# A change to a kernel

A Trainium2 kernel in raw Bass. Each change is traced through the code before it is run; then its result is given, and at the end why.

## The inputs

From the reference program:

~~~python
D_MODEL = 1024
BATCH = 1
SEQ = 2048
DEPTH = 1
ATTN_HEADS = 8
ATTN_KV_HEADS = 2
ATTN_HEAD_DIM = 64
ATTN_GROUP = ATTN_HEADS // ATTN_KV_HEADS
WINDOW = 128
ATTN_BLOCK = 128
ROT_DIM = ATTN_HEAD_DIM // 4
ROPE_THETA = 500000.0
ATTN_Q_WIDTH = ATTN_HEADS * ATTN_HEAD_DIM
ATTN_KV_WIDTH = ATTN_KV_HEADS * ATTN_HEAD_DIM
DN_HEADS = 4
DN_KEY_DIM = 128
DN_VAL_DIM = 128
DN_CONV = 4
DN_CHUNK = 64
DN_K_WIDTH = DN_HEADS * DN_KEY_DIM
DN_V_WIDTH = DN_HEADS * DN_VAL_DIM
DN_CONV_DIM = 2 * DN_K_WIDTH + DN_V_WIDTH
MIX_WIDTH = ATTN_Q_WIDTH + DN_V_WIDTH
FFN_HIDDEN = ((-(-8 * D_MODEL // 3) + 255) // 256) * 256
NORM_EPS = 1e-6
IN_SPLIT_SIZES = (ATTN_Q_WIDTH, ATTN_KV_WIDTH, ATTN_KV_WIDTH, DN_CONV_DIM,
                  DN_HEADS, DN_HEADS, DN_V_WIDTH, D_MODEL, D_MODEL)
IN_WIDTH = sum(IN_SPLIT_SIZES)
kernel_name = "hybrid_swa_sink_gdn_swiglu_adaln"
F32 = jnp.float32
_drawn_inputs = setup_inputs
def setup_inputs(seed: int = 0) -> dict:
    key = jax.random.key(seed)
    ks = jax.random.split(key, 24)
    D = D_MODEL
    def nrm(k, shape, fan_in):
        return jax.random.normal(k, shape, F32) * (fan_in ** -0.5)
    def gain(k, shape):
        return 1.0 + 0.02 * jax.random.normal(k, shape, F32)
    x = jax.random.normal(ks[0], (BATCH, SEQ, D), F32)
    c = jax.random.normal(ks[1], (BATCH, D), F32)
    offset = jax.random.randint(ks[2], (BATCH, 1), 0, 4096, dtype=jnp.int32)
    positions = offset + jnp.arange(SEQ, dtype=jnp.int32)[None, :]
    dt = jnp.exp(jax.random.uniform(ks[13], (DEPTH, DN_HEADS), F32,
                                    jnp.log(0.001), jnp.log(0.1)))
    return {
        "x": x,
        "c": c,
        "positions": positions,
        "ada_w": nrm(ks[3], (DEPTH, D, 6 * D), D),
        "ada_b": 0.01 * jax.random.normal(ks[4], (DEPTH, 6 * D), F32),
        "norm1_g": gain(ks[5], (DEPTH, D)),
        "w_in": nrm(ks[6], (DEPTH, D, IN_WIDTH), D),
        "conv_w": nrm(ks[7], (DEPTH, DN_CONV, 1, DN_CONV_DIM), DN_CONV),
        "q_norm_g": gain(ks[8], (DEPTH, ATTN_HEAD_DIM)),
        "k_norm_g": gain(ks[9], (DEPTH, ATTN_HEAD_DIM)),
        "sinks": 0.5 * jax.random.normal(ks[10], (DEPTH, ATTN_HEADS), F32),
        "a_log": jnp.log(jax.random.uniform(ks[11], (DEPTH, DN_HEADS), F32, 1.0, 16.0)),
        "dt_bias": dt + jnp.log(-jnp.expm1(-dt)),
        "dn_norm_g": gain(ks[12], (DEPTH, DN_VAL_DIM)),
        "w_branch": nrm(ks[14], (DEPTH, MIX_WIDTH, D), ATTN_Q_WIDTH),
        "w_out": nrm(ks[15], (DEPTH, D, D), D),
        "norm2_g": gain(ks[16], (DEPTH, D)),
        "w_gate_up": nrm(ks[17], (DEPTH, D, 2 * FFN_HIDDEN), D),
        "w_down": nrm(ks[18], (DEPTH, FFN_HIDDEN, D), FFN_HIDDEN),
    }
def setup_inputs(seed=0):
    import zlib
    import numpy as np
    out = dict(_drawn_inputs(seed))
    spreads = {}
    factors = {'ada_b': 3.852,
     'norm1_g': 6.297,
     'q_norm_g': 36.043,
     'k_norm_g': 33.046,
     'sinks': 200.0,
     'dn_norm_g': 22.564,
     'norm2_g': 15.323}
    for name, (base, spread) in spreads.items():
        noise = np.random.default_rng([zlib.crc32(name.encode()), seed]).standard_normal(out[name].shape)
        drawn = base * np.exp(spread * noise) if base else spread * noise
        out[name] = __import__('jax').numpy.asarray(drawn.astype(out[name].dtype))
    for name, factor in factors.items():
        out[name] = (out[name] * factor).astype(out[name].dtype)
    return out
~~~

## The kernel

This version passes the check below. Parts that the changes do not touch are left out, as marked.

~~~python
import concourse.bass as bass
from concourse import mybir
import numpy as np
P = 128
D = 1024
SEQ = 2048
HEADS, KV_HEADS, HEAD_DIM = 8, 2, 64
GROUP = HEADS // KV_HEADS
ROT = HEAD_DIM // 4
THETA = 500000.0
DN_HEADS, DN_DIM, TAPS = 4, 128, 4
FFN = 2816
# ... lines 13 to 16 left out
NT = BLK // P
# ... lines 18 to 24 left out
BASE = 32
NBASE = P // BASE
NC = NT * DN_HEADS
GROUPS = P // 32
GCK = 32 + NC
# ... lines 30 to 78 left out
    for first, count in FFN_GROUPS:
# ... lines 80 to 98 left out
        for _, count in FFN_GROUPS:
# ... lines 100 to 107 left out
    for _, kind in UNITS:
# ... lines 109 to 117 left out
ADA_PIECE = (2, 0, 3, 1) + tuple(range(4, 12))
# ... lines 119 to 125 left out
    def __init__(self, sem, per, before=0):
        self.sem, self.per, self.before = sem, per, before
    def at(self, b, n):
        return b * self.per + (self.before + n)
def layer_program(nc, x, cond, pos, ada_w, ada_bc, g1, g2, qkg, sinks, a_log, dt_bias, conv_w,
                  dn_g, w_ba_cols, wstream, out):
    fp32, fp32r, i8, i32 = mybir.dt.float32, mybir.dt.float32r, mybir.dt.int8, mybir.dt.int32
    ALU, ACT, AX = mybir.AluOpType, mybir.ActivationFunctionType, mybir.AxisListType
# ... lines 134 to 136 left out
    def at(name, shape, dt, offset):
        t = nc.alloc_sbuf_tensor_at(name, shape, dt, offset=offset)
        return t, offset + -(-int(np.prod(shape[1:])) * size[dt] // 32) * 32
    def sb(name, shape, dt=fp32):
        t, top[0] = at(name, shape, dt, top[0])
        return t
# ... lines 143 to 177 left out
    gc_diag, _ = at("gc_diag", [GCK, DN_HEADS, P], fp32r, o)
    zone5 = top[0]
    HW = [P, DN_HEADS, P]
    place_t = zone5 + 20480
    place_d = zone5 + 18432
    place_s = zone5 + 22528
# ... lines 184 to 190 left out
    st_nt, st_at, st_kd, st_vr = [
        [at(f"st_{n}{k}", HW, fp32, zone5 + (4 * k + i) * 2048)[0] for k in range(2)]
        for i, n in enumerate(("nt", "at", "kd", "vr"))]
    t_E, o = at("t_E", HW, fp32, zone5 + 16384)
    t_dT, o = at("t_dT", HW, fp32, o)
    t_sq, _ = at("t_sq", [P, 2 * DN_HEADS, P], fp32, place_s)
    lc_nt, lc_t, lc_u = [
        [at(f"lc_{n}{k}", HW, fp32, zone5 + (3 * k + i) * 2048)[0] for k in range(2)]
        for i, n in enumerate(("nt", "t", "u"))]
    lc_at, o = at("lc_at", HW, fp32, zone5 + 12288)
    lc_kd, o = at("lc_kd", HW, fp32, o)
    lc_r, o = at("lc_r", HW, fp32, o)
# ... lines 203 to 211 stand in the diff
    ada_buf += [at("ada_buf4", [P, KD, 512], fp32, zone5)[0]]
    nf, o = at("nf", [P, 2, BLK], fp32, o)
    hs = []
    for k in range(2):
# ... lines 216 to 221 left out
    br_a, q = at("br_a", [P, BLK], fp32, zone5 + 20480)
# ... lines 223 to 227 left out
    top[0] = max(mix_end, o)
    ident = sb("ident", [P, P])
    tri = sb("tri", [P, P])
    gtm = sb("gtm", [P, P])
# ... lines 232 to 237 stand in the diff
    rows_of = sb("rows_of", [GCK, NT, P], fp32r)
    g_wide = sb("g_wide", [P, GCK])
    above = sb("above", [P, P], fp32r)
    m_prev = sb("m_prev", [P, P], i8)
# ... lines 242 to 252 left out
    state = sb("state", HW)
# ... lines 254 to 276 left out
    NPOS = SEQ // P
    pos_i, o = at("pos_i", [P, NPOS], i32, place_pos)
    pos_f, o = at("pos_f", [P, NPOS], fp32, o)
    ang, o = at("ang", [P, NPOS, ROT // 2], fp32, o)
    turn, o = at("turn", [P, NPOS, ROT // 2], fp32, o)
    ang_r, o = at("ang_r", [P, NPOS, ROT // 2], fp32, o)
    park_nt, park_at, park_kd, park_vr, image_t, image_u = [
        nc.dram_tensor(f"scratch_{n}", (P, NC, P), fp32, kind="Internal").ap()
        for n in ("nt", "at", "kd", "vr", "t", "u")]
    gb = nc.alloc_psum_tensor("gb", [P, 4 * 512], fp32)
    mb = nc.alloc_psum_tensor("mb", [P, 4 * 512], fp32)
    def slot(b, u):
        return (b * U_PER + u) % RING
    def bank(j):
        return gb[:, (j % 4) * 512:(j % 4) * 512 + 512]
# ... lines 292 to 301 left out
    def by_parity(ap):
        return ap.rearrange("p (a b) n -> p b a n", b=2)
    def heads_of(t):
# ... lines 305 to 310 stand in the diff
        return ap[r * n:r * n + n, :, c * n:c * n + n]
    def over_heads(ap, n=4):
        return ap.unsqueeze(2).to_broadcast([P, n, P])
    def each_head(ap, n=4):
        return ap.unsqueeze(1).to_broadcast([P, n, P])
    def sig(name, per, before=0):
        return Signal(nc.alloc_semaphore(name), per, before)
# ... lines 318 to 324 left out
    w_high = sig("w_high", U_PER)
    w_ready = sig("w_ready", U_PER, RING)
    full = sig("full", J_PER, J_PER)
    half_done = sig("half_done", HALVES, HALVES)
    a_evac, v_evac = nc.alloc_semaphore("a_evac"), nc.alloc_semaphore("v_evac")
    conv_done = sig("conv_done", DNT)
    silu_done = sig("silu_done", DNT, 2)
    n_sq, n_scaled, n_high, n_ready = [sig(f"n_{s}", 2 * KD, KD) for s in ("sq", "scaled", "high", "ready")]
    n_added = sig("n_added", 2 * (KD - 1), OPEN_ADDS)
    n_stat, n_ms, n_pow, n_spread = [sig(f"n_{s}", 2, 1) for s in ("stat", "ms", "pow", "spread")]
    x_loaded = sig("x_loaded", 64, 16)
    x1_loaded = sig("x1_loaded", 16)
    x1_out, x1_done = sig("x1_out", KD), sig("x1_done", KD)
    stored = sig("stored", 64, 64)
    ba_evac, ba_turned = sig("ba_evac", 1), sig("ba_turned", 1)
    g_exp, g_add, g_abs, g_y1, g_ln, g_ready, g_sums, g_cp, g_diff, g_all = [
        sig(f"s_g_{s}", 1) for s in ("exp", "add", "abs", "y1", "ln", "ready", "sums", "cp", "diff", "all")]
    gc_rows, gc_spread, gc_high, gc_ready = [sig(s, 1) for s in ("gc_rows", "gc_spread", "gc_high", "gc_ready")]
    at_squared, at_ssq, at_rstd, qk_ready, qk_turned, qT_ready = [
        sig(s, NT) for s in ("at_squared", "at_ssq", "at_rstd", "qk_ready", "qk_turned", "qT_ready")]
    scores, own_copied = [sig(s, 2 * NT) for s in ("scores", "own_copied")]
    maxed, exped, probs_ready = [sig(s, 2 * NT) for s in ("maxed", "exped", "probs_ready")]
    probs_turned, probsT_ready = sig("probs_turned", 2 * NT), sig("probsT_ready", 2 * NT)
    attn_out, attn_saved = sig("attn_out", NT), sig("attn_saved", NT)
    tok_turned, d_sq, d_ssq, d_root, vr_ready, kd_ready, masked, gram, decays, f_ready, q_decayed = [
        sig(s, NT) for s in ("tok_turned", "d_sq", "d_ssq", "d_root", "vr_ready", "kd_ready", "masked", "gram", "decays",
# ... lines 351 to 357 stand in the diff
    vr_loaded, ak_loaded = sig("vr_loaded", 64), sig("ak_loaded", 128)
    x_prod, x_ready, y_prod, t_merged, ks_prod, r_ready, x2_prod, x2_ready, up_prod, u_merged = [
        sig(s, NT) for s in ("x_prod", "x_ready", "y_prod", "t_merged", "ks_prod", "r_ready", "x2_prod", "x2_ready",
                             "up_prod", "u_merged")]
    z_prod, v_ready, kv_prod, s_ready = (sig("z_prod", NT), sig("v_ready", NT), sig("kv_prod", NT), sig("s_ready", NT, 1))
    o_sq, o_ssq, o_rstd, o_ready, o_turned, dn_saved = [
        sig(s, NT) for s in ("o_sq", "o_ssq", "o_rstd", "o_ready", "o_turned", "dn_saved")]
    oT_high, oT_ready = sig("oT_high", 2), sig("oT_ready", 2)
    gate_open, mg_full, mg_high, mg_ready = [sig(s, KD) for s in ("gate_open", "mg_full", "mg_high", "mg_ready")]
    hid_high, hid_ready = sig("hid_high", NFT), sig("hid_ready", NFT)
    consts_in, cond_in, pool_set, pos_in, picks_set, picks_summed, w_ba_in = [
        nc.alloc_semaphore(s) for s in ("consts_in", "cond_in", "pool_set", "pos_in", "picks_set", "picks_summed", "w_ba_in")]
    ada_in = [nc.alloc_semaphore(f"ada_in{k}") for k in range(5)]
    c_silu, ada_rows, ada_kept, ada_done, ada_prod, ada_read, ang_done, sin_done, nea_exp = [
        nc.alloc_semaphore(s) for s in ("c_silu", "ada_rows", "ada_kept", "ada_done", "ada_prod", "ada_read", "ang_done",
                                        "sin_done", "nea_exp")]
    zeroed = nc.alloc_semaphore("zeroed")
# ... lines 375 to 383 left out
    with nc.Block() as block:
        @block.sync
        def _(sp):
# ... lines 387 to 392 left out
            first_half, last_half = slice(0, 4), slice(4, 8)
# ... lines 394 to 427 left out
                sp.dma_start(dst[:], src).then_inc(consts_in, 16)
            for dst, src in ((snk, sinks), (al, a_log), (dtb, dt_bias)):
                sp.dma_start(dst[:, :], src.to_broadcast([P, src.shape[1]])).then_inc(consts_in, 16)
            def clear_images():
                sp.wait_ge(pool_set, 1)
                for t in range(NT):
                    for image in (image_t, image_u):
                        sp.dma_start(image[:, heads_of(t), :], state[:, :, :]).then_inc(zeroed, 16)
            def park(b, t):
                sp.wait_ge(f_ready.sem, f_ready.at(b, t + 1))
                for kept, staged in ((park_nt, st_nt), (park_at, st_at), (park_kd, st_kd), (park_vr, st_vr)):
                    sp.dma_start(kept[:, heads_of(t), :], staged[t % 2][:, :, :]).then_inc(parked[t % 2].sem, 16)
            def gather(b):
# ... lines 441 to 464 stand in the diff
                sp.dma_start(tile[t % 2][:, :, :], image[:, heads_of(t), :]).then_inc(tri_loaded[t % 2].sem, 16)
            def load_key_part(t):
                sp.dma_start(lc_nt[t % 2][:, :, :], park_nt[:, heads_of(t), :]).then_inc(tri_loaded[t % 2].sem, 16)
            def load_images(t):
                load_image(t, image_t, lc_t)
                load_image(t, image_u, lc_u)
            def load_values(t):
                sp.dma_start(lc_r[:, :, :], park_vr[:, heads_of(t), :]).then_inc(vr_loaded.sem, 16)
            def load_products(t):
                sp.dma_start(lc_at[:, :, :], park_at[:, heads_of(t), :]).then_inc(ak_loaded.sem, 16)
                sp.dma_start(lc_kd[:, :, :], park_kd[:, heads_of(t), :]).then_inc(ak_loaded.sem, 16)
            for b in range(NB):
                for u in range(U_PER):
# ... lines 478 to 488 left out
                    if u == U_GATE + 12:
                        sp.wait_ge(imaged_t.sem, imaged_t.at(b, 16 * NBASE))
                        sp.wait_ge(imaged_u.sem, imaged_u.at(b, 16 * NBASE))
# ... lines 492 to 508 left out
                    if b < LAST and u in (U_BRANCH + 3, U_BRANCH + 4):
                        if u == U_BRANCH + 3:
                            sp.wait_ge(kv_prod.sem, kv_prod.at(b, NT))
                        for k in (0, 2):
                            part = slice(4 * (u - U_BRANCH - 3) + k, 4 * (u - U_BRANCH - 3) + k + 2)
# ... lines 514 to 520 left out
        def _(pool):
# ... lines 522 to 577 left out
        def _(act):
# ... lines 579 to 586 left out
            def split(b, u):
# ... lines 588 to 592 left out
                act.activation(w_hi[s][:, :], w_raw[s][:, :], ACT.Copy).then_inc(w_high.sem, 1)
# ... lines 594 to 615 left out
            def keep_rows(turn):
# ... lines 617 to 619 left out
                act.activation(ada_total(turn), ada_bank(turn), ACT.Copy).then_inc(ada_kept, 1)
# ... lines 621 to 645 left out
            def channel_out(b, c):
                act.wait_ge(full.sem, full.at(b, j_dn(b, c) + 1))
                act.activation(qkv[:, c, HALO:], bank(j_dn(b, c)), ACT.Copy).then_inc(a_evac, 1)
            for b in range(NB):
# ... lines 650 to 655 left out
                act.activation(ba_sb[:, :], bank(j_ba(b)), ACT.Copy).then_inc(a_evac, 2)
                ba = mb[:, 0:NT * 8].rearrange("p (t n) -> p t n", t=NT)
                sums = mb[:, 512:512 + 32].rearrange("p (a t h) -> p a t h", a=2, t=NT)
                for c in range(DNT + 1):
# ... lines 660 to 669 left out
                    if c == 3:
                        act.wait_ge(g_add.sem, g_add.at(b, 1))
                        act.activation(g_e[:, :, :], ba[:, :, 0:4], ACT.Exp, scale=-1.0).then_inc(g_exp.sem, 1)
                        act.activation(g_l[:, :, :], g_a[:, :, :], ACT.Abs)
                        act.drain()
                        act.activation(g_c[:, :, :], g_l[:, :, :], ACT.Exp, scale=-1.0).then_inc(g_abs.sem, 1)
# ... lines 676 to 678 left out
                    if c == 9:
                        act.wait_ge(g_sums.sem, g_sums.at(b, 1))
                        act.activation(gcs[:, :, :, :], sums, ACT.Copy).then_inc(g_cp.sem, 1)
                        act.activation(g_egc[:, :, :], sums[:, 0], ACT.Exp)
                        act.activation(g_dl[:, :, :], sums[:, 1], ACT.Exp)
                    if c == 11:
# ... lines 685 to 687 left out
                        act.activation(gc_diag[:, :, :], gc_full[:, :, :], ACT.Copy).then_inc(gc_high.sem, 1)
                def token_out(c):
                    j = J_AT + 2 * c
                    act.wait_ge(full.sem, full.at(b, j + 2))
                    act.activation(proj[:, :, c * 256:c * 256 + 256], pair(j), ACT.Copy).then_inc(a_evac, 2)
# ... lines 693 to 741 left out
                def keep_qk(t):
                    act.wait_ge(qk_turned.sem, qk_turned.at(b, t + 1))
                    act.activation(qT[:, :, :], m(0), ACT.Copy)
                    act.activation(kT[t % 2][:, :], m(1)[:, 0, :], ACT.Copy).then_inc(qT_ready.sem, 1)
                def own_scores(t, g):
                    act.wait_ge(scores.sem, scores.at(b, 2 * t + g + 1))
                    act.activation(by_parity(sc[:, 4 * g:4 * g + 4, 0:P]), halves(0), ACT.Copy).then_inc(own_copied.sem, 1)
# ... lines 749 to 754 left out
                def normalise(t, g):
                    act.wait_ge(summed.sem, summed.at(b, 2 * t + g + 1))
                    for h in range(4 * g, 4 * g + 4):
                        last = act.activation(sc[:, h, 0:P], sc[:, h, 0:P], ACT.Copy, scale=a_sm[:, h:h + 1])
                    last.then_inc(probs_ready.sem, 1)
# ... lines 760 to 772 stand in the diff
                    act.activation(oT[:, 0:4, t * P:t * P + P], m(0), ACT.Copy).then_inc(attn_saved.sem, 1)
                def gate_out(i):
                    act.wait_ge(full.sem, full.at(b, J_GATE + i + 1))
                    act.activation(gates[:, i, :], bank(J_GATE + i), ACT.Copy).then_inc(a_evac, 1)
                def keep_x(t):
                    act.wait_ge(x_prod.sem, x_prod.at(b, t + 1))
                    act.activation(block_of(lc_x, 1, 0, BASE), block_of(chain(t), 1, 0, BASE), ACT.Copy)
                    act.activation(block_of(lc_x, 3, 2, BASE), block_of(chain(t), 3, 2, BASE), ACT.Copy
                                   ).then_inc(x_ready.sem, 1)
                def keep_x2(t):
                    act.wait_ge(x2_prod.sem, x2_prod.at(b, t + 1))
                    act.activation(block_of(lc_x, 1, 0, 64), block_of(chain(t), 1, 0, 64), ACT.Copy).then_inc(x2_ready.sem, 1)
                def new_values(t):
                    act.wait_ge(z_prod.sem, z_prod.at(b, t + 1))
                    for h in range(DN_HEADS):
                        last = act.activation(lc_v[:, h, :], m(2)[:, h, :], ACT.Copy, scale=g_br[:, t, h:h + 1])
# ... lines 789 to 846 left out
                act.activation(oA_hi[:, :, :], oT[:, 0:4, :], ACT.Copy).then_inc(oT_high.sem, 1)
# ... lines 848 to 856 left out
                act.activation(oD_hi[:, :, :], oT[:, 4:8, :], ACT.Copy).then_inc(oT_high.sem, 1)
                for i in range(KD + 1):
# ... lines 859 to 862 left out
                    if i:
                        act.wait_ge(mg_full.sem, mg_full.at(b, i))
                        act.activation(mg_hi[:, i - 1, :], br_m[(i - 1) % 2][:, :], ACT.Copy).then_inc(mg_high.sem, 1)
# ... lines 866 to 907 left out
        def _(dve):
# ... lines 909 to 914 left out
            def modulation(turn):
                v, half = divmod(ADA_PIECE[turn], 2)
                dve.wait_ge(ada_prod, turn + 1)
                dst = (mod_b, mod_a, mod_g)[v % 3][:, v // 3, half * 4:half * 4 + 4]
                dve.tensor_tensor(dst, ada_bank(turn)[:, 0:4], cbias[:, v, half * 4:half * 4 + 4], ALU.add).then_inc(ada_read, 1)
                if v % 3 == 1:
                    dve.drain()
                    dve.tensor_scalar(dst, dst, 1.0, None, ALU.add)
                    dve.drain()
                    dve.tensor_tensor(dst, dst, nrm_g[:, v // 3, half * 4:half * 4 + 4], ALU.mult)
                    dve.drain()
            def ada_sums(turn):
# ... lines 927 to 929 left out
                for k in range(KD):
                    if k == 0:
                        last = dve.tensor_scalar(total, buf[:, k, :], cs[:, 0:1], None, ALU.mult)
                    else:
                        dve.drain()
                        last = dve.scalar_tensor_tensor(total, buf[:, k, :], cs[:, k:k + 1], total, ALU.mult, ALU.add)
# ... lines 936 to 943 left out
            def norm_add(b, which, k):
                dve.wait_ge(n_sq.sem, n_sq.at(b, KD * which + k + 1))
                dve.drain()
                dve.tensor_tensor(n_acc[:, :], n_acc[:, :], square_of(which, k), ALU.add).then_inc(n_added.sem, 1)
            def norm_mean(b, which):
                dve.wait_ge(n_stat.sem, n_stat.at(b, which + 1))
                dve.tensor_scalar(n_ss[:, :], mb[:, 0:NT], 1.0 / D, EPS, ALU.mult, ALU.add).then_inc(n_ms.sem, 1)
# ... lines 951 to 957 left out
            def norm_low(b, which, mod, k, hi, lo):
                dve.wait_ge(n_high.sem, n_high.at(b, KD * which + k + 1))
                dve.scalar_tensor_tensor(lo[:, k, :], nf[:, k % 2, :], mod_b[:, mod, k:k + 1],
                                         hi[:, k, :].bitcast(fp32), ALU.add, ALU.subtract).then_inc(n_ready.sem, 1)
# ... lines 962 to 967 stand in the diff
            dve.drain()
            dve.tensor_tensor(of_tile[:, 0, :], of_tile[:, 0, :], of_tile[:, 1, :], ALU.add).then_inc(picks_summed, 1)
            dve.wait_ge(cond_in, 16 * N_COND)
            dve.wait_ge(c_silu, 1)
            def angles():
# ... lines 973 to 978 left out
                for quarter, dst in ((0.0, ang_r), (0.25, ang)):
                    dve.tensor_scalar(turn[:, :, :], ang[:, :, :], 1.0 / TWO_PI, quarter, ALU.mult, ALU.add)
                    dve.drain()
                    dve.tensor_scalar(turn[:, :, :], turn[:, :, :], MAGIC, None, ALU.add)
# ... lines 983 to 986 left out
                    for part in (T1, T2, T3):
                        dve.scalar_tensor_tensor(dst[:, :, :], turn[:, :, :], -part, src[:, :, :], ALU.mult, ALU.add)
                        dve.drain()
                        src = dst
                    if quarter:
                        dve.tensor_scalar(dst[:, :, :], dst[:, :, :], float(np.pi / 2), None, ALU.add)
# ... lines 993 to 1036 left out
            def prepare(b, t, step):
# ... lines 1038 to 1061 left out
                else:
                    dve.drain()
                    dve.tensor_tensor(rot[:, :, 0], rot_c[:, :, 0], rot_s[:, :, 1], ALU.subtract)
                    dve.tensor_tensor(rot[:, :, 1], rot_c[:, :, 1], rot_s[:, :, 0], ALU.add).then_inc(qk_ready.sem, 1)
            for b in range(NB):
# ... lines 1067 to 1070 left out
                def gates_2():
# ... lines 1072 to 1078 left out
                    dve.tensor_scalar(g_y[:, :, :], g_c[:, :, :], 1.0, None, ALU.add).then_inc(g_y1.sem, 1)
# ... lines 1080 to 1141 left out
                def key_norms(t):
# ... lines 1143 to 1145 left out
                    dve.tensor_scalar(d_ss[:, :], d_ss[:, :], EPS, None, ALU.add).then_inc(d_ssq.sem, 1)
# ... lines 1147 to 1186 left out
                for step in range(5):
                    prepare(b, 0, step)
                split(b, U_GATE + 1)
                def sink_column():
                    dve.drain()
                    dve.tensor_copy(sc[:, :, P:P + 1], snk[:, :].unsqueeze(2))
                def max_scores(t, g):
                    wait_alone(dve, own_copied, own_copied.at(b, 2 * t + g + 1))
                    older = halves(1)
                    if t == 0 and b == 0:
                        if g:
                            dve.drain()
                        dve.tensor_scalar(by_parity(prev_sc[:, :, :]), older, neg_first[:, 0:1], None, ALU.add)
                        dve.drain()
                        older = by_parity(prev_sc[:, :, :])
                    dve.copy_predicated(out=by_parity(sc[:, 4 * g:4 * g + 4, 0:P]),
                                        mask=m_prev[:, :].unsqueeze(1).unsqueeze(1).to_broadcast([P, 2, 2, P]),
                                        data=older)
                    dve.drain()
                    dve.tensor_reduce(a_mx[:, 4 * g:4 * g + 4], sc[:, 4 * g:4 * g + 4, :], AX.X, ALU.max)
                    dve.drain()
                    dve.tensor_scalar(a_mx[:, 4 * g:4 * g + 4], a_mx[:, 4 * g:4 * g + 4], -1.0, None, ALU.mult
                                      ).then_inc(maxed.sem, 1)
                def split_probs(t, g):
                    dve.wait_ge(probs_turned.sem, probs_turned.at(b, 2 * t + g + 1))
# ... lines 1212 to 1222 stand in the diff
                    for c in range(first, first + count):
                        last = sweep(c)
                    if first + count == BASE - 1:
# ... lines 1226 to 1232 stand in the diff
                    dve.wait_ge(ks_prod.sem, ks_prod.at(b, t + 1))
                    dve.wait_ge(vr_loaded.sem, vr_loaded.at(b, 16 * (t + 1)))
                    for h in range(DN_HEADS):
                        last = dve.scalar_tensor_tensor(lc_r[:, h, :], m(2)[:, h, :], g_negc[:, t, h:h + 1], lc_r[:, h, :],
                                                        ALU.mult, ALU.add)
                    last.then_inc(r_ready.sem, 1)
                def merge_u(t):
                    dve.wait_ge(up_prod.sem, up_prod.at(b, t + 1))
                    dve.tensor_copy(block_of(lc_u[t % 2], 0, 1, 64), block_of(chain(t), 0, 1, 64)).then_inc(u_merged.sem, 1)
                def update_state(t):
                    dve.wait_ge(kv_prod.sem, kv_prod.at(b, t + 1))
                    for h in range(DN_HEADS):
                        last = dve.scalar_tensor_tensor(state[:, h, :], state[:, h, :], g_dl[:, t, h:h + 1], m(2)[:, h, :],
                                                        ALU.mult, ALU.add)
                    last.then_inc(s_ready.sem, 1)
                def out_mean(t):
                    dve.wait_ge(o_sq.sem, o_sq.at(b, t + 1))
                    dve.tensor_reduce(o_ss[:, :], lc_v[:, :, :], AX.X, ALU.add)
                    dve.drain()
                    dve.scalar_tensor_tensor(o_ss[:, :], o_ss[:, :], 1.0 / DN_DIM, g_qe[:, t, :], ALU.mult, ALU.add
# ... lines 1253 to 1262 left out
                first = 0
                for t, (n0, n1, n2) in enumerate(((4, 5, 8), (4, 6, 4))):
                    g = 4 * t
                    if t == 0:
                        split_gate(g)
                    sink_column()
                    max_scores(t, 0)
                    if t:
# ... lines 1271 to 1277 stand in the diff
                    max_scores(t, 1)
                    if t:
                        split_gate(g + 1)
                    prepare(b, t + 1, 0)
                    sweeps(first + n0, n1)
                    if t:
                        split_gate(g + 2)
                        sweeps(first + n0 + n1, n2)
                    for half in range(2):
                        split_probs(t, half)
                    if t == 0:
                        split_gate(g + 2)
                    for step in range(1, 5):
                        prepare(b, t + 1, step)
                    split_gate(g + 3)
                    if t == 0:
                        sweeps(first + n0 + n1, n2)
                    first += n0 + n1 + n2
                for t in (2, 3):
# ... lines 1297 to 1299 left out
                    if t < NT - 1:
                        prepare(b, t + 1, 0)
                        dve.wait_ge(qk_turned.sem, qk_turned.at(b, t + 1))
                        for step in range(1, 5):
                            prepare(b, t + 1, step)
# ... lines 1305 to 1313 left out
                    for half in range(2):
                        split_probs(t, half)
# ... lines 1316 to 1345 left out
                for i in range(KD + 1):
                    if i < KD:
# ... lines 1348 to 1355 left out
                        dve.tensor_tensor(br_m[i % 2][:, :], br_a[:, :], br_d[:, :], ALU.add).then_inc(mg_full.sem, 1)
# ... lines 1357 to 1430 left out
        def _(pe):
# ... lines 1432 to 1445 left out
            def ada_row_sums(turn, some=range(KD)):
# ... lines 1447 to 1450 left out
                for k in some:
                    if turn < ADA_FIRST and k % 4 == 0:
                        pe.wait_ge(ada_in[turn] if k else ada_half[turn], 16)
                    rows = slice(32 * (k % GROUPS), 32 * (k % GROUPS) + 32)
# ... lines 1455 to 1507 left out
            def by_group(b, j, hi, lo):
                pe.wait_ge(w_ba_in, 16)
                free_bank(b, j)
                for part in (hi, lo):
                    for k in range(KD):
                        rows = slice(32 * (k % GROUPS), 32 * (k % GROUPS) + 32)
# ... lines 1514 to 1516 left out
            def by_token(b, u, j, half, hi, lo, kn=4):
# ... lines 1518 to 1522 left out
                for t in range(NT):
                    for k in range(kn):
                        for part in range(3):
                            l = (lo if part == 1 else hi)[:, half * kn + k, t * P:t * P + P]
                            w = (w_lo if part == 2 else w_hi)[s][:, k * 256:k * 256 + 256]
                            first = half == 0 and k == 0 and part == 0 and t % 2 == 0
# ... lines 1529 to 1531 left out
            def turn_qk(b, t):
# ... lines 1533 to 1535 left out
                pe.transpose(m(1)[:, 0, :], qk[:, HEADS * HEAD_DIM:QKW], ident[:, :]).then_inc(qk_turned.sem, 1)
            for b in range(NB):
# ... lines 1538 to 1562 left out
                for c in range(2, DNT):
# ... lines 1564 to 1570 left out
                    if c == 8:
# ... lines 1572 to 1574 left out
                        pe.matmul(mb[:, 528:544], ones[:, :], g2d, start=True, stop=True).then_inc(g_sums.sem, 1)
# ... lines 1576 to 1646 left out
                def score(t, g):
# ... lines 1648 to 1651 left out
                    for old, keys in enumerate((kT[t % 2], kT[(t + 1) % 2])):
                        for a in range(2):
                            for parity in range(2):
                                rows = slice(64 * parity, 64 * parity + 64)
                                last = pe.matmul(m(parity)[:, 2 * old + a, :], qT[rows, 2 * g + a, :], keys[rows, :],
                                                 start=True, stop=True)
                    last.then_inc(scores.sem, 1)
                def turn_probs(t):
                    pe.wait_ge(maxed.sem, maxed.at(b, 2 * t + 2))
                    for g in range(2):
                        pe.wait_ge(probs_ready.sem, probs_ready.at(b, 2 * t + g + 1))
                        for h in range(4):
                            last = pe.transpose(m(g)[:, h, :], sc[:, 4 * g + h, 0:P], ident[:, :])
# ... lines 1665 to 1679 left out
                def level_x(t):
                    if t < 2:
                        pe.wait_ge(s_ready.sem, s_ready.at(b, t))
                    if t == 3:
                        pe.wait_ge(u_merged.sem, u_merged.at(b, t))
                    if t == 0 and b == 0:
                        pe.wait_ge(ada_read, 8)
                    pe.wait_ge(tri_loaded[t % 2].sem, tri_loaded[t % 2].at(b, 48 * (t // 2 + 1)))
                    nt, tt = lc_nt[t % 2], lc_t[t % 2]
# ... lines 1689 to 1695 stand in the diff
                    uu = lc_u[t % 2]
                    for h in range(DN_HEADS):
                        pe.matmul(block_of(chain(t), 1, 0, BASE)[:, h, :], block_of(uu, 1, 1, BASE)[:, h, :],
                                  block_of(lc_x, 1, 0, BASE)[:, h, :], start=True, stop=True)
                    for p in (2, 0):
                        for h in range(DN_HEADS):
                            last = pe.matmul(block_of(chain(t), p, p + 1, BASE)[:, h, :], block_of(lc_x, p + 1, p, BASE)[:, h, :],
                                             block_of(uu, p + 1, p + 1, BASE)[:, h, :], start=True, stop=True)
                    last.then_inc(y_prod.sem, 1)
                def keys_state(t):
                    pe.wait_ge(s_ready.sem, s_ready.at(b, t))
                    if t < 2:
                        pe.wait_ge(t_merged.sem, t_merged.at(b, t + 1))
                    each(m(2), lambda h: dn_cols(4 + h, t), lambda h: state[:, h, :], ks_prod)
                def level_x2(t):
                    pe.wait_ge(t_merged.sem, t_merged.at(b, t + 1))
# ... lines 1712 to 1718 stand in the diff
                         lambda h: block_of(lc_u[t % 2], 1, 1, 64)[:, h, :], up_prod)
                def solve(t):
                    pe.wait_ge(u_merged.sem, u_merged.at(b, t + 1))
                    pe.wait_ge(r_ready.sem, r_ready.at(b, t + 1))
                    each(m(2), lambda h: lc_u[t % 2][:, h, :], lambda h: lc_r[:, h, :], z_prod)
                def delta_products(t):
# ... lines 1725 to 1728 left out
                    for h in range(DN_HEADS):
                        pe.matmul(m(3)[:, h, :], dn_cols(h, t), state[:, h, :], start=True, stop=False)
                        pe.matmul(m(3)[:, h, :], lc_at[:, h, :], lc_v[:, h, :], start=False, stop=True)
                    each(m(2), lambda h: lc_kd[:, h, :], lambda h: lc_v[:, h, :], kv_prod)
                def turn_delta(t):
                    pe.wait_ge(o_ready.sem, o_ready.at(b, t + 1))
                    for h in range(DN_HEADS):
                        last = pe.transpose(m(3)[:, h, :], t_o[:, h, :], ident[:, :])
# ... lines 1737 to 1837 left out
                if b < LAST:
# ... lines 1839 to 1843 left out
                    by_feature(b + 1, u, j, h_hi, h_lo, first=12, count=12).then_inc(full.sem, 1)
# ... lines 1845 to 1893 left out
    for first, count in FFN_GROUPS:
# ... lines 1895 to 1928 left out
~~~

## The check

Each version is built for the chip and then run in the instruction-level simulator with its race detector on. The run must end, and the outputs must be finite and agree with the reference within bounds. A version can fail by a data race, a semaphore race, a deadlock, NaN or inf, wrong values, a read of memory that it has not written, or a refusal by the build. The simulator fills memory that was never written with NaN and refuses most reads of bytes that still belong to an earlier tile. The race detector takes semaphore waits and drains, with what follows from them, as order. Queue order serves between TensorE's matmuls and transposes, except in the row-tile case below; on another engine it does not order a compute instruction's write after an earlier compute instruction's read, whatever the distance. It also counts as data races, when nothing orders them, two engines on one PSUM bank and 32-partition quadrant, reads included; two matmuls from different row tiles of one tiling mode into one bank and quadrant; and two Pool instructions in which different Q7 cores both read or both write the same 16 partitions, the cores being counted from each operand's start partition. A wait on an engine's compute instruction covers its earlier compute instructions. Most reads of SBUF or PSUM bytes last written under another tensor's name are refused, padding included.

## Change 1, to the kernel above

~~~diff
--- before.py
+++ after.py
@@ -203,9 +203,9 @@
     lc_x, o = at("lc_x", HW, fp32, o)
     lc_v, o = at("lc_v", HW, fp32, o)
     t_o, mix_end = at("t_o", HW, fp32, place_o)
-    nt_c, o = at("nt_c", [NBASE * NC, BASE, BASE], fp32, zone5 + 6144)
-    tmp_c, _ = at("tmp_c", [NBASE * NC, BASE * BASE // 4], fp32, o)
-    inv_c, _ = at("inv_c", [NBASE * NC, BASE, BASE], fp32, zone5 + 18432)
+    nt_c, o = at("nt_c", [P, BASE, BASE], fp32, zone5 + 6144)
+    tmp_c, _ = at("tmp_c", [P, BASE * BASE // 4], fp32, o)
+    inv_c, _ = at("inv_c", [P, BASE, BASE // 2], fp32, zone5 + 18432)
     acc = [at(f"conv_acc{k}", [P, BLK], fp32, place_t + 2048 * k)[0] for k in range(2)]
     ba_sb, _ = at("ba_sb", [P, BLK], fp32, place_d)
     xs, o = at("xs", [P, KD, BLK], fp32, zone5)
@@ -232,6 +232,7 @@
     ones = sb("ones", [P, P])
     ident_r = sb("ident_r", [P, P], fp32r)
     w_ba = sb("w_ba", [P, KD, 32])
+    parity = sb("parity", [P, 2])
     gather8 = sb("gather8", [P, 2 * DN_HEADS])
     of_head = sb("of_head", [P, DN_HEADS])
     of_tile = sb("of_tile", [P, 2, NT])
@@ -305,6 +306,12 @@
         return slice(t * DN_HEADS, (t + 1) * DN_HEADS)
     def base_blocks(ap, n):
         return ap[n * BASE:(n + 1) * BASE, :, n * BASE:(n + 1) * BASE].rearrange("r q c -> q r c")
+    def in_order(ap):
+        return ap.rearrange("p h (k a j) -> p h k j a", a=2, j=BASE // 2)
+    def by_slots(ap):
+        return ap.rearrange("q r (a j) -> q a r j", a=2)
+    def by_columns(ap):
+        return ap.rearrange("q (j a) r -> q a j r", a=2)
     def chain(c):
         return m(2) if c < 2 else m(1)
     def block_of(ap, r, c, n):
@@ -351,7 +358,7 @@
                              "f_ready", "q_decayed")]
     parked = [sig(f"parked{k}", 128) for k in range(2)]
     gathered, imaged_t, imaged_u, first_t, first_u = [
-        sig(s, 16 * NBASE) for s in ("gathered", "imaged_t", "imaged_u", "first_t", "first_u")]
+        sig(s, (32 if s == "gathered" else 16) * NBASE) for s in ("gathered", "imaged_t", "imaged_u", "first_t", "first_u")]
     begun, inverted, transposed = sig("begun", 1), sig("inverted", 1), sig("transposed", 1)
     summed = sig("summed", 2 * NT)
     tri_loaded = [sig(f"tri_loaded{k}", 96) for k in range(2)]
@@ -441,24 +448,29 @@
                 for k in range(2):
                     sp.wait_ge(parked[k].sem, parked[k].at(b, 128))
                 for n in range(NBASE):
-                    sp.dma_start(nt_c[n * NC:(n + 1) * NC, :, :], base_blocks(park_nt, n)).then_inc(gathered.sem, 16)
+                    for half in range(2):
+                        sp.dma_start(nt_c[2 * n * NC + half:2 * (n + 1) * NC:2, :, :], base_blocks(park_nt, n)
+                                     ).then_inc(gathered.sem, 16)
             def first_rows(n):
-                return slice(n * NC, n * NC + DN_HEADS), slice(n * NC + DN_HEADS, (n + 1) * NC)
+                first = 2 * n * NC
+                return slice(first, first + 2 * DN_HEADS), slice(first + 2 * DN_HEADS, first + 2 * NC)
+            def both(ap):
+                return ap.rearrange("(q a) m n -> q a m n", a=2)
             def write_images(b):
                 sp.wait_ge(inverted.sem, inverted.at(b, 1))
                 if b == 0:
                     sp.wait_ge(zeroed, 16 * 2 * NT)
                 for n in range(NBASE):
-                    sp.dma_start(base_blocks(image_t, n)[0:DN_HEADS], inv_c[first_rows(n)[0], :, :]).then_inc(first_t.sem, 16)
+                    sp.dma_start(by_slots(base_blocks(image_t, n)[0:DN_HEADS]), both(inv_c[first_rows(n)[0], :, :])).then_inc(first_t.sem, 16)
                 for n in range(NBASE):
-                    sp.dma_start(base_blocks(image_t, n)[DN_HEADS:NC], inv_c[first_rows(n)[1], :, :]).then_inc(imaged_t.sem, 16)
+                    sp.dma_start(by_slots(base_blocks(image_t, n)[DN_HEADS:NC]), both(inv_c[first_rows(n)[1], :, :])).then_inc(imaged_t.sem, 16)
                 sp.wait_ge(transposed.sem, transposed.at(b, 1))
                 for n in range(NBASE):
-                    sp.dma_start(base_blocks(image_u, n)[0:DN_HEADS], nt_c[first_rows(n)[0], :, :]).then_inc(first_u.sem, 16)
+                    sp.dma_start(by_columns(base_blocks(image_u, n)[0:DN_HEADS]), both(nt_c[first_rows(n)[0], 0:BASE // 2, :])).then_inc(first_u.sem, 16)
                 sp.wait_ge(first_t.sem, first_t.at(b, 16 * NBASE))
                 load_image(0, image_t, lc_t)
                 for n in range(NBASE):
-                    sp.dma_start(base_blocks(image_u, n)[DN_HEADS:NC], nt_c[first_rows(n)[1], :, :]).then_inc(imaged_u.sem, 16)
+                    sp.dma_start(by_columns(base_blocks(image_u, n)[DN_HEADS:NC]), both(nt_c[first_rows(n)[1], 0:BASE // 2, :])).then_inc(imaged_u.sem, 16)
                 sp.wait_ge(first_u.sem, first_u.at(b, 16 * NBASE))
                 load_image(0, image_u, lc_u)
             def load_image(t, image, tile):
@@ -760,13 +772,14 @@
                 def begin_inverse():
                     act.wait_ge(f_ready.sem, f_ready.at(b, NT))
                     flat = inv_c[:, :, :].rearrange("p r c -> p (r c)")
-                    act.activation(inv_c[:, :, :], ones[0:NBASE * NC, 0:BASE].unsqueeze(1).to_broadcast([NBASE * NC, BASE, BASE]),
-                                   ACT.Copy, scale=0.0)
+                    half = BASE // 2
+                    act.activation(inv_c[:, :, :], ones[:, 0:half].unsqueeze(1).to_broadcast([P, BASE, half]), ACT.Copy, scale=0.0)
                     act.drain()
-                    act.activation(flat[:, 0:BASE * BASE:BASE + 1], ones[0:NBASE * NC, 0:BASE], ACT.Copy).then_inc(begun.sem, 1)
+                    act.activation(flat[:, 0:496:33], ones[:, 0:half], ACT.Copy, scale=parity[:, 0:1])
+                    act.activation(flat[:, 16:512:33], ones[:, 0:half], ACT.Copy, scale=parity[:, 1:2]).then_inc(begun.sem, 1)
                 def end_inverse():
                     act.wait_ge(inverted.sem, inverted.at(b, 1))
-                    act.activation(nt_c[:, :, :], inv_c[:, :, :].rearrange("p r c -> p c r"), ACT.Copy
+                    act.activation(nt_c[:, 0:BASE // 2, :], inv_c[:, :, :].rearrange("p r c -> p c r"), ACT.Copy
                                    ).then_inc(transposed.sem, 1)
                 def attention_out(t):
                     act.wait_ge(attn_out.sem, attn_out.at(b, t + 1))
@@ -962,6 +975,7 @@
             dve.wait_ge(pool_set, 1)
             dve.memset(g_wide[:, :], 0.0)
             dve.tensor_reduce(gather8[:, :], ident[:, :].rearrange("p (q c) -> p c q", c=32)[:, 0:2 * DN_HEADS, :], AX.X, ALU.add)
+            dve.tensor_reduce(parity[:, :], ident[:, :].rearrange("p (n a) -> p a n", a=2), AX.X, ALU.add)
             dve.tensor_reduce(of_head[:, :], ident[:, :].rearrange("p (q h) -> p h q", h=DN_HEADS), AX.X, ALU.add)
             dve.tensor_reduce(of_tile[:, :, :], ident[:, 0:64].rearrange("p (a t h) -> p a t h", a=2, t=8)[:, :, 0:NT, :],
                               AX.X, ALU.add)
@@ -1212,11 +1226,11 @@
                     dve.tensor_tensor(pT[g][0][:, :, :], m(g), each_head(tri[:, :]), ALU.mult)
                     dve.tensor_tensor(pT[g][1][:, :, :], m(g), each_head(gtm[:, :]), ALU.mult).then_inc(probsT_ready.sem, 1)
                 def sweep(c):
-                    n, w = BASE - 1 - c, c + 1
+                    n, w = BASE - 1 - c, c // 2 + 1
                     step = tmp_c[:, 0:n * w].rearrange("p (r c) -> p r c", c=w)
                     dve.drain()
-                    dve.tensor_tensor(step, nt_c[:, c, c + 1:BASE].unsqueeze(2).to_broadcast([NBASE * NC, n, w]),
-                                      inv_c[:, c:c + 1, 0:w].to_broadcast([NBASE * NC, n, w]), ALU.mult)
+                    dve.tensor_tensor(step, nt_c[:, c, c + 1:BASE].unsqueeze(2).to_broadcast([P, n, w]),
+                                      inv_c[:, c:c + 1, 0:w].to_broadcast([P, n, w]), ALU.mult)
                     dve.drain()
                     return dve.tensor_tensor(inv_c[:, c + 1:BASE, 0:w], inv_c[:, c + 1:BASE, 0:w], step, ALU.add)
                 def sweeps(first, count):
@@ -1226,7 +1240,9 @@
                         last.then_inc(inverted.sem, 1)
                 def merge_t(t):
                     dve.wait_ge(y_prod.sem, y_prod.at(b, t + 1))
-                    for kept, r, c in ((lc_t, 1, 0), (lc_u, 2, 3), (lc_u, 0, 1)):
+                    dve.tensor_copy(in_order(block_of(lc_t[t % 2], 1, 0, BASE))[:, :, 0],
+                                    block_of(chain(t), 1, 0, BASE).rearrange("p h (j a) -> p h j a", a=2))
+                    for kept, r, c in ((lc_u, 2, 3), (lc_u, 0, 1)):
                         last = dve.tensor_copy(block_of(kept[t % 2], r, c, BASE), block_of(chain(t), r, c, BASE))
                     last.then_inc(t_merged.sem, 1)
                 def residual(t):
@@ -1271,7 +1287,7 @@
                         split_gate(g)
                     if t == 0:
                         dve.wait_ge(begun.sem, begun.at(b, 1))
-                        dve.wait_ge(gathered.sem, gathered.at(b, 16 * NBASE))
+                        dve.wait_ge(gathered.sem, gathered.at(b, 32 * NBASE))
                     sweeps(first, n0)
                     if t == 0:
                         split_gate(g + 1)
@@ -1689,7 +1705,7 @@
                     for p in (0, 2):
                         for h in range(DN_HEADS):
                             last = pe.matmul(block_of(chain(t), p + 1, p, BASE)[:, h, :], block_of(nt, p, p + 1, BASE)[:, h, :],
-                                             block_of(tt, p, p, BASE)[:, h, :], start=True, stop=True)
+                                             in_order(block_of(tt, p, p, BASE))[:, h, 0], start=True, stop=True)
                     last.then_inc(x_prod.sem, 1)
                 def level_y(t):
                     pe.wait_ge(x_ready.sem, x_ready.at(b, t + 1))
@@ -1712,7 +1728,7 @@
                     if t < 2:
                         pe.wait_ge(r_ready.sem, r_ready.at(b, t + 1))
                     each(block_of(chain(t), 1, 0, 64), lambda h: block_of(lc_nt[t % 2], 0, 1, 64)[:, h, :],
-                         lambda h: block_of(lc_t[t % 2], 0, 0, 64)[:, h, :], x2_prod)
+                         lambda h: in_order(block_of(lc_t[t % 2], 0, 0, 64))[:, h], x2_prod)
                 def level_u(t):
                     pe.wait_ge(x2_ready.sem, x2_ready.at(b, t + 1))
                     each(block_of(chain(t), 0, 1, 64), lambda h: block_of(lc_x, 1, 0, 64)[:, h, :],
~~~

### Trace

1. The hunks in order.
- `nt_c`, `tmp_c` and `inv_c` go from 64 to 128 partitions. `inv_c` shrinks to [P,32,16].
- A new SBUF tensor `parity` [P,2] is added.
- New views `in_order`, `by_slots` and `by_columns`.
- `gathered` goes from 16 to 32 per base block.
- `gather` issues 8 DMAs with partition step 2. `write_images` stores through `both(...)`.
- `begin_inverse` and `end_inverse` use the half-width `inv_c`.
- DVE fills `parity`.
- `sweep` uses w = c//2+1.
- `merge_t` writes `lc_t` in permuted order.
- The DVE wait becomes 32*NBASE.
- `level_x` and `level_x2` read `lc_t` through `in_order`.

2. Space. NBASE is 4. The old partition count NBASE*NC doubles to P = 128, so NC = 16 and NT = 4. `nt_c` is 4096 B at zone5+6144, ending at 10240. `tmp_c` is 1024 B, ending at 11264. `inv_c` is 32*16*4 = 2048 B, from 18432 to 20480, where it used to end at 22528. `parity` adds one 32-byte allocation, so growth is negligible.

3. Do partitions 64 to 127 of these bytes meet other live tiles? `t_dT` and `lc_x` both cover 18432 to 20480. ACT writes `inv_c` only after `f_ready.at(b, NT)`, as before, and the tiles used before that point span all partitions.
`keep_x` later writes `lc_x` blocks (1,0) and (3,2), in partitions 32-63 and 96-127. The second block is newly over `inv_c`. The image stores are the last reads of `inv_c`. Previously block (1,0) already overlapped partitions 32-63, which stores of n=2 and n=3 read. Both `keep_x` copies follow the same `x_prod` wait, so the chain that had to order the old overlap also covers the new one. The exact place of `load_key_part(0)` is left out.

4. Gather. For n=0, half=0 writes partitions 0,2,..,30 and half=1 writes 1,3,..,31, both from the same [16,32,32] source. For n=3 they are 96,98,..,126 and 97,..,127. Each slice has 16 entries, and together they write all 128 partitions under the name `nt_c`. Eight DMAs times 16 give 128. `per` is 32*4 = 128, and the wait is at 32*NBASE = 128. For b=1 the wait is 256. Only the complete count passes, so intermediate counts cannot satisfy the wait.

5. Is `parity` right, and written before use? The view "p (n a) -> p a n" sums ident[p, 2n+a] over n, so column a is 1 where p%2 == a. It is reduced after `pool_set`, beside the `gather8` reduce that reads the same `ident`. ACT reads it only at `begin_inverse`, after `f_ready`, long after DVE's start-up. The loop variable `parity` in `score` is local to that function.

6. Diagonal. `flat` has 512 elements. `0:496:33` has 16 entries; 33k = 16*(2k)+k is row 2k, slot k. `16:512:33` is row 2k+1, slot k, ending at 511. Even partitions therefore get column 2k in slot k and odd ones column 2k+1. The wrong-parity writes store 0 over 0. The two instructions touch disjoint elements, a drain follows the zero fill, and `begun` on the second covers the first. `ones[:, 0:half]` matches the 16 entries.

7. Sweep. At c=0, n=31 and w=1: the odd partitions' slot 0 is column 1, whose row 0 is zero, so zero is added. At c=16, n=15 and w=9: 135 elements fit the 256 of `tmp_c`. At c=30, n=1 and w=16. For odd c, both parities need exactly (c+1)/2 slots, and w = c//2+1 equals that. The drains between multiply and add remain. Both SBUF inputs start at partition 0, so there is no quadrant mismatch.

8. Transpose. `end_inverse` writes nt_c[:, 0:16, :] from "p r c -> p c r", shape [P,16,32] on both sides, after `inverted`. Element [j, r] is inv[r, 2j+a]. `by_columns` stores it at image_u row 2j+a, column r, so `image_u` keeps natural order. `by_slots` stores `image_t` column 2j+a at position a*16+j. Shapes agree: [4,2,32,16] and [4,2,16,32] for the first heads, 12 in place of 4 for the rest. Partition sets of 8 and 24 complete each 32.

9. Do all shown consumers of `lc_t` undo the permutation? `in_order` views (k a j) as k, j, a, which is natural column order. `level_x` takes 32 columns as [16,2]. `level_x2` takes 64 as [2,16,2]. `merge_t` writes block (1,0) through the same view, with source split "(j a)", so the merged block is permuted like the diagonal ones. The (0,1) block is zero in either order. `lc_u` is untouched. Free sizes of the matmuls are 32 and 64 on both sides, and `start=True` writes each output block whole. Later dims step elements only, which an engine operand allows.

10. `both` splits "(q a)" of the SBUF source, so dim 0 steps two partitions and dim 1 steps one. The Trainium skill's DMA engine page warns that a non-leading dim stepping whole partitions mis-addresses on the chip when it reaches the queue in that form. Would the store read bytes past `inv_c`, at 20480? Taken literally, yes. However, q and a are in natural order with steps 2 and 1, so they equal one run of 8 or 24 adjacent partitions, unlike the page's "(k p) f -> p k f", which cannot be joined. Whether the builder joins them is not printed. The DRAM side stays four-dimensional: q step 128, a step 16, r step 2048, j step 1. The Trainium skill does not give a dimension limit for a plain DMA. Both points stay open as risks, not as proved failures.

11. Order of the stores. `inverted` precedes the `inv_c` reads and `transposed` precedes the `nt_c` reads. `first_t` and `first_u` still count four DMAs of 16 each before `load_image(0, ...)`. ACT and DMA reading `inv_c` together is read against read.

12. Weighing. The arithmetic, the permutation, the counts and the new partitions all close. The riskiest new access is `both(inv_c[...])` stored into `by_slots(...)`: a refusal or a misread is possible there, through the partition split or the four dimensions. The line that favours it is `"(q a) m n -> q a m n"`, since its flat partitions are consecutive. The forecast is a pass, with considerable doubt resting on that one form.

Verdict before the run: it passes the check (chance of passing: 60 in 100).

### Result

The version was refused by the build.

~~~text
AssertionError: Cannot rearrange SBTensorHandle or PSumTensorHandle across different partitions
  line 392, in layer_program: @block.sync
  line 495, in _: write_images(b)
  line 464, in write_images: sp.dma_start(by_slots(base_blocks(image_t, n)[0:DN_HEADS]), both(inv_c[first_rows(n)[0], :, :])).then_inc(first_t.sem, 16)
  line 458, in both: return ap.rearrange("(q a) m n -> q a m n", a=2)
~~~

## Trying a fix

Steps 10 and 12 named this risk: `both` splits the partition dimension of `inv_c`, and the message refuses it at line 458, called from line 464. The repair selects each parity by a partition slice of step 2, in all four stores, and doubles their counts.

~~~diff
--- before.py
+++ after.py
@@ -359,5 +359,5 @@
     parked = [sig(f"parked{k}", 128) for k in range(2)]
     gathered, imaged_t, imaged_u, first_t, first_u = [
-        sig(s, (32 if s == "gathered" else 16) * NBASE) for s in ("gathered", "imaged_t", "imaged_u", "first_t", "first_u")]
+        sig(s, 32 * NBASE) for s in ("gathered", "imaged_t", "imaged_u", "first_t", "first_u")]
     begun, inverted, transposed = sig("begun", 1), sig("inverted", 1), sig("transposed", 1)
     summed = sig("summed", 2 * NT)
@@ -452,9 +452,8 @@
                         sp.dma_start(nt_c[2 * n * NC + half:2 * (n + 1) * NC:2, :, :], base_blocks(park_nt, n)
                                      ).then_inc(gathered.sem, 16)
-            def first_rows(n):
-                first = 2 * n * NC
-                return slice(first, first + 2 * DN_HEADS), slice(first + 2 * DN_HEADS, first + 2 * NC)
-            def both(ap):
-                return ap.rearrange("(q a) m n -> q a m n", a=2)
+            def first_rows(n, half):
+                first = 2 * n * NC + half
+                middle = first + 2 * DN_HEADS
+                return slice(first, middle, 2), slice(middle, 2 * (n + 1) * NC, 2)
             def write_images(b):
                 sp.wait_ge(inverted.sem, inverted.at(b, 1))
@@ -462,15 +461,23 @@
                     sp.wait_ge(zeroed, 16 * 2 * NT)
                 for n in range(NBASE):
-                    sp.dma_start(by_slots(base_blocks(image_t, n)[0:DN_HEADS]), both(inv_c[first_rows(n)[0], :, :])).then_inc(first_t.sem, 16)
+                    for half in range(2):
+                        sp.dma_start(by_slots(base_blocks(image_t, n)[0:DN_HEADS])[:, half],
+                                     inv_c[first_rows(n, half)[0], :, :]).then_inc(first_t.sem, 16)
                 for n in range(NBASE):
-                    sp.dma_start(by_slots(base_blocks(image_t, n)[DN_HEADS:NC]), both(inv_c[first_rows(n)[1], :, :])).then_inc(imaged_t.sem, 16)
+                    for half in range(2):
+                        sp.dma_start(by_slots(base_blocks(image_t, n)[DN_HEADS:NC])[:, half],
+                                     inv_c[first_rows(n, half)[1], :, :]).then_inc(imaged_t.sem, 16)
                 sp.wait_ge(transposed.sem, transposed.at(b, 1))
                 for n in range(NBASE):
-                    sp.dma_start(by_columns(base_blocks(image_u, n)[0:DN_HEADS]), both(nt_c[first_rows(n)[0], 0:BASE // 2, :])).then_inc(first_u.sem, 16)
-                sp.wait_ge(first_t.sem, first_t.at(b, 16 * NBASE))
+                    for half in range(2):
+                        sp.dma_start(by_columns(base_blocks(image_u, n)[0:DN_HEADS])[:, half],
+                                     nt_c[first_rows(n, half)[0], 0:BASE // 2, :]).then_inc(first_u.sem, 16)
+                sp.wait_ge(first_t.sem, first_t.at(b, 32 * NBASE))
                 load_image(0, image_t, lc_t)
                 for n in range(NBASE):
-                    sp.dma_start(by_columns(base_blocks(image_u, n)[DN_HEADS:NC]), both(nt_c[first_rows(n)[1], 0:BASE // 2, :])).then_inc(imaged_u.sem, 16)
-                sp.wait_ge(first_u.sem, first_u.at(b, 16 * NBASE))
+                    for half in range(2):
+                        sp.dma_start(by_columns(base_blocks(image_u, n)[DN_HEADS:NC])[:, half],
+                                     nt_c[first_rows(n, half)[1], 0:BASE // 2, :]).then_inc(imaged_u.sem, 16)
+                sp.wait_ge(first_u.sem, first_u.at(b, 32 * NBASE))
                 load_image(0, image_u, lc_u)
             def load_image(t, image, tile):
@@ -500,6 +507,6 @@
                         load_products(0)
                     if u == U_GATE + 12:
-                        sp.wait_ge(imaged_t.sem, imaged_t.at(b, 16 * NBASE))
-                        sp.wait_ge(imaged_u.sem, imaged_u.at(b, 16 * NBASE))
+                        sp.wait_ge(imaged_t.sem, imaged_t.at(b, 32 * NBASE))
+                        sp.wait_ge(imaged_u.sem, imaged_u.at(b, 32 * NBASE))
                         load_key_part(1)
                         load_images(1)
~~~

Each store now reads 4 or 12 partitions through a plain slice of step 2, the form `gather` uses, against a DRAM view with three dimensions. Eight stores of 16 give 128 per signal, which the printed waits ask for. A left-out wait on `imaged_t` or `imaged_u` would still ask for 64. The split moving operands of `level_x` and `level_x2` may be refused next. A pass is more likely than not. Chance of passing: 68 in 100.

The patched version passed the check.

The run confirms that strided partition slices build, that the doubled counts close, and that the reordered reads in `level_x` and `level_x2`, which the forecast doubted, are accepted with right values; the patched version was not run on a chip. The patch cures the fault and keeps the half-width inverse. It gives up the single DMA per store: 32 image stores per block in place of 16. No printed wait is left to mend.

## Why change 1 failed

The rule comes from the message: a `rearrange` of an `SBTensorHandle` or `PSumTensorHandle` may not split its partition axis. The Trainium skill's SBUF page agrees for compute operands: partitions come from dim 0 alone. Before the change the stores passed `inv_c` and `nt_c` slices whole, and the `rearrange` in `base_blocks` reached only DRAM tensors.

On a chip. The build refuses this version, so no program exists and nothing reaches a chip.

The trace in hindsight. Step 10 reached the exact form and then discounted it: "they equal one run of 8 or 24 adjacent partitions". Adjacency of the result does not remove the second dimension that steps partitions, and the step noted that no printed line joins the two. Step 12 still took the consecutive partitions as the line in its favour.

The other new views, `in_order`, `by_slots` and `by_columns`, split only free or DRAM dimensions. `both` was the only one to split SBUF partitions, which the printed code shows. The four DRAM dimensions, step 10's other risk, were not tested as written, since in the patched version each store indexes one parity and leaves three.

Steps 5 to 7 and 9 agree with the printed code on recount, and the patched version, which keeps those lines, passed.

To carry over. When a change adds a `rearrange` for a DMA, check whether its pattern splits the partition axis of an SBUF operand; consecutive partitions do not make that split acceptable to this builder, so do the splitting on the DRAM side, or in separate DMAs on strided partition slices, and then raise the semaphore counts and their waits with the number of DMAs.
